# A change to a kernel

A Trainium2 kernel in raw Bass. Each change is traced through the code before it is run; then its result is given, and at the end why.

## The inputs

From the reference program:

~~~python
D_MODEL = 1024
BATCH = 1
SEQ = 1024
DEPTH = 1
D_MIX = D_MODEL
D_CONV = D_MIX // 2
CONV_GROUPS = 8
D_GLA = D_MIX - D_CONV
GLA_HEADS = 4
HEAD_V = D_GLA // GLA_HEADS
HEAD_K = HEAD_V // 2
D_GLA_K = GLA_HEADS * HEAD_K
GATE_RANK = 16
GATE_NORMALIZER = 16.0
CHUNK = 64
D_FF = 2816
CONV_WIDTH = 3
EPS = 1e-6
SPLIT_SIZES = (D_CONV, D_CONV, D_CONV,
               D_GLA_K, D_GLA_K, D_GLA, D_GLA,
               GATE_RANK, GATE_RANK)
D_IN = sum(SPLIT_SIZES)
N_MIXERS = 2
RMS_EPS = 1e-6
MLA_HEADS = 8
QK_NOPE_DIM = 128
QK_ROPE_DIM = 64
V_HEAD_DIM = 128
Q_LORA_RANK = 384
KV_LORA_RANK = 256
ROPE_THETA = 10000.0
Q_BLOCK = 128
MLA_WIDTH = MLA_HEADS * V_HEAD_DIM
MLA_QK_DIM = QK_NOPE_DIM + QK_ROPE_DIM
MLA_IN_WIDTH = Q_LORA_RANK + KV_LORA_RANK + QK_ROPE_DIM + MLA_WIDTH
HYENA_WIDTH = D_MODEL
HYENA_ORDER = 2
SHORT_CONV = 3
POS_EMB_DIM = 33
POS_BANDS = (POS_EMB_DIM - 1) // 2
FILTER_HIDDEN = 64
N_DIRS = 2
DECAY_TARGET = 1e-2
FAST_DECAY_PCT = 0.3
def setup_inputs(seed=0):
    out = dict(first_inputs(seed))
    for name, value in second_inputs(seed + 1).items():
        if name != "x":
            out[name + "_2"] = value
    return out
def setup_inputs(seed=0):
    import zlib
    import numpy as np
    out = dict(_drawn_inputs(seed))
    spreads = {}
    factors = {'gate_bias_fwd': 4.613,
     'gate_bias_bwd': 4.299,
     'l0_norm_2': 8.0,
     'l0_q_norm_2': 8.0,
     'l0_kv_norm_2': 8.0,
     'final_norm_2': 5.9}
    for name, (base, spread) in spreads.items():
        noise = np.random.default_rng([zlib.crc32(name.encode()), seed]).standard_normal(out[name].shape)
        drawn = base * np.exp(spread * noise) if base else spread * noise
        out[name] = jnp.asarray(drawn.astype(out[name].dtype))
    for name, factor in factors.items():
        out[name] = (out[name] * factor).astype(out[name].dtype)
    return out
~~~

## The kernel

This version passes the check below. Parts that the changes do not touch are left out, as marked.

~~~python
from contextlib import ExitStack
import concourse.bass as bass
from concourse import mybir
ACT = mybir.ActivationFunctionType
ALU = mybir.AluOpType
AX = mybir.AxisListType
F32 = mybir.dt.float32
F32R = mybir.dt.float32r
U8 = mybir.dt.uint8
P = 128
T = 1024
HT = 512
D = 1024
KT = D // P
# ... lines 15 to 28 left out
RING = 3
STG = 2
U_CONV = 13
U_OUT = 25
U_FF = 33
U_LOOP = U_FF + 4
U_L0 = 99
# ... lines 36 to 38 left out
C_PRE, C_POST, C_FPRE, C_FPOST, C_L0, C_FIN = (KT * n for n in range(6))
# ... lines 40 to 46 left out
def block_kernel(nc, xT, w_units, cols, w_gate, cos_t, sin_t, ident_t, mask_t, outT):
    ctx = ExitStack()
    with ctx:
        def sem(name):
            return ctx.enter_context(nc.semaphore(name))
# ... lines 52 to 63 left out
        ones = sb("ones", [P, P])
# ... lines 65 to 69 left out
        rstd = sb("rstd", [P, T])
        root = sb("root", [P, T])
        sq = sb("sq", [P, 2, T])
# ... lines 73 to 80 left out
        yo, = over(("yo", [P, KT, T], F32))
# ... lines 82 to 101 left out
        ah, al, cc, uu = over(("ah", [P, 4, T], F32R), ("al", [P, 4, T], F32R), ("cc", [P, 2, T], F32),
# ... lines 103 to 110 left out
        psum = ctx.enter_context(nc.psum_tensor("psum", [P, 8, HT], F32))
        def bank(n):
            return psum[:, n, :]
        def slot(n):
            return psum[:, 2 * n:2 * n + 2, :].rearrange("p a b -> p (a b)")
# ... lines 116 to 121 left out
        def chunk_kv(c):
            q = c // 2
            return bank(4 + 2 * (c % 2) + q // 4)[:, q % 4 * P:q % 4 * P + P]
        w_loaded = [sem(f"w_loaded{i}") for i in range(STG)]
        w_high, w_split = sem("w_high"), sem("w_split")
        unit_done = sem("unit_done")
        col_in, const_in, x_in = sem("col_in"), sem("const_in"), [sem(f"x_in{k}") for k in range(KT)]
        ones_set, m01_set, pad_set = sem("ones_set"), sem("m01_set"), sem("pad_set")
        mask_set = sem("mask_set")
        h_hi, h_lo, sq_ready, sq_used = sem("h_hi"), sem("h_lo"), sem("sq_ready"), sem("sq_used")
        root_ready, rstd_ready, evac = sem("root_ready"), sem("rstd_ready"), sem("evac")
        go_silu, spilled = sem("go_silu"), [sem(f"spilled{j}") for j in range(3)]
        gate_done, gate_fn, la_ready, cum_ready = sem("gate_done"), sem("gate_fn"), sem("la_ready"), sem("cum_ready")
        prod_ready, conv_mid, conv_sum = sem("prod_ready"), sem("conv_mid"), sem("conv_sum")
        ya_hi, ya_lo = sem("ya_hi"), sem("ya_lo")
        q_in, k_in, v_in, g_in = sem("q_in"), sem("k_in"), sem("v_in"), sem("g_in")
        exp_qk, to_last, exp_last, prep_done = sem("exp_qk"), sem("to_last"), sem("exp_last"), sem("prep_done")
        kout_ready = sem("kout_ready")
        kt_done, vt_done, kot_ready, vv_ready = sem("kt_done"), sem("vt_done"), sem("kot_ready"), sem("vv_ready")
# ... lines 141 to 147 stand in the diff
        down_done, down_evac = sem("down_done"), sem("down_evac")
        rope_in, rope_part, kp_sum, kp_hi, kp_lo = sem("rope_in"), sem("rope_part"), sem("kp_sum"), sem("kp_hi"), sem("kp_lo")
        csq_ready, cacc_step, csum_done, c_root, c_rstd = sem("csq_ready"), sem("cacc_step"), sem("csum_done"), sem("c_root"), sem("c_rstd")
        c_norm, c_hi, c_lo = sem("c_norm"), sem("c_hi"), sem("c_lo")
        gate_silu, gate_out = sem("gate_silu"), [sem(f"gate_out{j}") for j in range(3)]
        piece_done, piece_hi, piece_out = sem("piece_done"), sem("piece_hi"), sem("piece_out")
        qp_part, qp_sum, qp_hi, qp_lo = sem("qp_part"), sem("qp_sum"), sem("qp_hi"), sem("qp_lo")
        s_done, s_max, s_bias, s_exp = sem("s_done"), sem("s_max"), sem("s_bias"), sem("s_exp")
        s_inv, p_ready, t_done, pt_hi, pt_lo = sem("s_inv"), sem("p_ready"), sem("t_done"), sem("pt_hi"), sem("pt_lo")
        pv_done, og_ready = sem("pv_done"), sem("og_ready")
        gate_in, head_out = [sem(f"gate_in{g}") for g in range(2)], [sem(f"head_out{g}") for g in range(2)]
        o_in, oh_ready, ol_ready = [sem("o_in0"), sem("o_in1")], sem("oh_ready"), sem("ol_ready")
        res_in, half_done, y_scaled = [sem(f"res_in{m}") for m in range(KT)], sem("half_done"), sem("y_scaled")
        fin_half, out_half = sem("fin_half"), sem("out_half")
        fsq_ready, facc_step, fin_ready, out_done = sem("fsq_ready"), sem("facc_step"), sem("fin_ready"), sem("out_done")
# ... lines 163 to 166 left out
        PIECES = (
# ... lines 168 to 170 left out
        AHEAD = ("K0", "K1", "N0", "R0")
        PAIR = len(PIECES[0]) + len(PIECES[1])
        def pieces(pair, par, step, place, last):
            base, found = pair * PAIR + (len(AHEAD) + len(PIECES[0]) * par), []
# ... lines 175 to 183 left out
        def _(sync):
            def load(u, s, reuse):
                if reuse is not None:
                    sync.wait_ge(w_split, reuse)
# ... lines 188 to 196 left out
            for k in range(KT):
                sync.wait_ge(fin_half, k + 1)
                sync.dma_start(outT[k, :, 0:HT], y3[:, k, 0:HT]).then_inc(out_half, DMA)
            sync.wait_ge(out_half, KT * DMA)
        @block.gpsimd
        def _(pool):
            pool.memset(ones[:, :], 1.0)
# ... lines 204 to 211 left out
            def split(u, s, slot_, loaded, used):
                pool.wait_ge(w_loaded[s], loaded)
                if used is not None:
                    pool.wait_ge(unit_done, used)
                pool.tensor_tensor(wh[:, slot_], wstage[:, s], ones[:, :].unsqueeze(1).to_broadcast([P, 8, P]),
                                   ALU.mult).then_inc(w_high, 1)
                pool.wait_ge(w_high, u + 1)
                pool.tensor_tensor(wl[:, slot_], wstage[:, s], wh[:, slot_].bitcast(F32),
                                   ALU.subtract).then_inc(w_split, 1)
            for u in range(6):
                split(u, u % STG, u % RING, DMA * (u // STG + 1), u - RING + 1 if u >= RING else None)
            main = NU // 6
            with pool.Fori(1, main) as i:
                for j in range(6):
                    split(i * 6 + j, j % STG, j % RING, i * (3 * DMA) + DMA * (j // STG + 1),
# ... lines 227 to 233 stand in the diff
        @block.tensor
        def _(pe):
            SPLIT = ((wh, 0), (wh, 1), (wl, 0))
            def products(out, wslot, b, x, xk, start, stop):
                for n, (w, part) in enumerate(SPLIT):
                    for half in range(2):
                        t = slice(half * HT, half * HT + HT)
                        mm = pe.matmul(out[:, t], w[:, wslot, b, :], x[part][:, xk, t],
                                       start=start and n == 0, stop=stop and n == 2)
                return mm
            def unit(out, wslot, x):
                for k in range(KT):
                    mm = products(out, wslot, k, x, k, k == 0, k == KT - 1)
                mm.then_inc(unit_done, 1)
            def first_units(wslots, n):
                for k in range(KT):
                    pe.wait_ge(h_lo, n * KT + k + 1)
                    for j, wslot in enumerate(wslots):
                        mm = products(slot(j), wslot, k, (hh, hl), k, k == 0, k == KT - 1)
                        if k == KT - 1:
                            mm.then_inc(unit_done, 1)
                    pe.wait_ge(sq_ready, n * KT + k + 1)
                    sums(slot(3), sq[:, k % 2, :], k == 0, k == KT - 1).then_inc(sq_used, 1)
            def sums(out, x, start=True, stop=True):
                for half in range(2):
# ... lines 259 to 264 stand in the diff
            first_units((0,), 0)
            def spilled_units(i):
                for j in range(3):
                    pe.wait_ge(w_split, i * 3 + (j + 2))
                    if isinstance(i, int):
                        if j == 2:
                            pe.wait_ge(evac, 1)
                    else:
                        pe.wait_ge(evac, i * 3 + (j - 1))
                    unit(slot((1 + j) % 3), (1 + j) % 3, H)
# ... lines 275 to 278 left out
            for g in range(HEADS):
                pe.wait_ge(evac, 11 + g)
                for half in range(2):
                    t = slice(half * HT, half * HT + HT)
                    mm = pe.matmul(slot((13 + g) % 3)[:, t], wg[:, g, :], lr[:, t], start=True, stop=True)
                mm.then_inc(gate_done, 1)
            with pe.Fori(0, 4) as j:
                for r in range(3):
                    pe.wait_ge(w_split, j * 3 + (U_CONV + r + 1))
                    pe.wait_ge(evac, j * 3 + (15 + r))
                    unit(slot((17 + r) % 3), (U_CONV + r) % RING, H)
            def gla_scores(h):
# ... lines 291 to 294 left out
                else:
                    pe.wait_ge(evac, 29)
# ... lines 297 to 323 left out
            def gla_output(h):
# ... lines 325 to 329 left out
                for n in range(TT):
# ... lines 331 to 333 left out
                    for c in (2 * n, 2 * n + 1):
                        tok = slice(c * CH, (c + 1) * CH)
# ... lines 336 to 339 left out
                sums(slot(0), sq[:, 0, :]).then_inc(osum_done, 1)
# ... lines 341 to 345 left out
            Y = [((yah, yal), k) for k in range(4)] + [((ybh, ybl), k) for k in range(4)]
            def out_unit(m, wslot, pslot):
                pe.wait_ge(w_split, m + (U_OUT + 1))
                if not isinstance(m, int):
                    pe.wait_ge(evac, m + 27)
                for k, (x, xk) in enumerate(Y):
                    if isinstance(m, int) and m == 0:
                        if k == 0:
                            pe.wait_ge(ya_lo, 4)
                        if k >= 4:
                            pe.wait_ge(yb_lo, k - 3)
# ... lines 357 to 376 stand in the diff
                for m in range(KT):
                    if not isinstance(groups, int) or groups or m >= 2:
                        pe.wait_ge(down_evac, groups * KT + (m - 1))
                    for kk in range(2):
                        mm = products(slot(2 + m % 2), (wslot + kk) % RING, m, (ah, al), 2 * buf + kk,
                                      kk == 0, kk == 1)
                    if m < KT - 1:
                        mm.then_inc(down_done, 1)
                    else:
                        mm.then_inc(unit_done, 2)
            def ff_group(i, d, first):
# ... lines 388 to 409 stand in the diff
                if j >= 3:
                    pe.wait_ge(evac, 37 + j - 2)
                unit(slot(j % 3), j % RING, H)
            def gate_unit(m, r):
# ... lines 414 to 420 stand in the diff
                pe.wait_ge(cacc_step, (QT, CT)[n])
                if n:
                    pe.wait_ge(c_root, 1)
                sums(slot(3), acc[:, :]).then_inc(csum_done, 1)
# ... lines 425 to 427 left out
            pe.wait_ge(evac, 51)
            pe.wait_ge(c_lo, CT)
            pe.wait_ge(kp_lo, 1)
            def project(out, wslot, b0, tiles, half):
                t = slice(half * HT, half * HT + HT)
                for n, k in enumerate(tiles):
                    for m, (w, x) in enumerate(((wh, ch), (wh, cl), (wl, ch))):
# ... lines 435 to 437 left out
            def piece(number, kind, bk, out_before, pair, par):
                ahead = kind in AHEAD
                u = U_ATT + (1 if kind[0] == "V" else (2, 3)[par] if ahead else 2 * par)
                pe.wait_ge(w_split, pair * 3 + (u + 1))
# ... lines 442 to 515 left out
            def last_products(m, k, halves=(0, 1)):
                for n in range(3):
                    w, part = SPLIT[n]
# ... lines 519 to 523 left out
            def first_heads(m, ks):
                pe.wait_ge(w_split, U_LAST + m + 1)
# ... lines 526 to 528 left out
                if ks[-1] == KT - 1:
                    mm.then_inc(unit_done, 1)
# ... lines 531 to 544 left out
            for m in range(2, KT - 1):
                pe.wait_ge(w_split, U_LAST + m + 1)
                if m >= 3:
                    pe.wait_ge(evac, 51 + m - 2)
                for k in range(KT):
                    mm = last_products(m, k)
# ... lines 551 to 567 stand in the diff
            for k in range(KT):
                act.dma_start(xin[:, k, :], xT[k]).then_inc(x_in[k], DMA)
            act.dma_start(wg[:, :, :], w_gate).then_inc(const_in, DMA)
            act.dma_start(idn[:, :], ident_t).then_inc(const_in, DMA)
            act.dma_start(rstd[:, 0:2 * P], mask_t).then_inc(const_in, DMA)
            def high_and_square(src, gain, n, k):
                act.activation(hh[:, k, :], src, ACT.Copy, scale=col[:, gain + k:gain + k + 1]).then_inc(h_hi, 1)
                if n * KT + k >= 2:
                    act.wait_ge(sq_used, n * KT + k - 1)
# ... lines 577 to 582 stand in the diff
                high_and_square(xin[:, k, :], C_PRE, 0, k)
            act.wait_ge(sq_used, KT)
            act.wait_ge(ones_set, 1)
            take_root(root[:, :], slot(3), D, None, root_ready)
            def spills(i):
                for j in range(3):
                    act.wait_ge(evac, i * 3 + (j + 2))
# ... lines 590 to 595 left out
            act.wait_ge(rstd_ready, 1)
            for g in range(HEADS):
                z = sq[:, g % 2, :]
                act.wait_ge(evac, 14 + g)
                if g:
                    act.wait_ge(la_ready, g)
                act.activation(root[:, :], z, ACT.Abs).then_inc(gate_fn, 1)
                act.wait_ge(gate_fn, 3 * g + 1)
                act.activation(root[:, :], root[:, :], ACT.Exp, scale=-1.0).then_inc(gate_fn, 1)
                act.wait_ge(gate_fn, 3 * g + 2)
                act.activation(root[:, :], root[:, :], ACT.Ln, bias=1.0).then_inc(gate_fn, 1)
# ... lines 607 to 621 left out
            with act.Fori(0, 4) as j:
# ... lines 623 to 626 left out
                act.activation(yah[:, j, :], conv[:, :], ACT.Copy).then_inc(ya_hi, 1)
# ... lines 628 to 634 left out
            def decay_q(h):
                e1, e2 = ((qk0, qk1)[h % 2][:, n, :] for n in range(2))
                if h < 2:
                    act.wait_ge(unit_done, U_OUT)
                act.activation(e1, cum[:, h, :], ACT.Exp, scale=1 / 16)
                act.activation(e2, cum[:, h, :], ACT.Exp, scale=-1 / 16).then_inc(exp_qk, 1)
            def turned_kv(h):
# ... lines 642 to 644 left out
                act.activation(kot[:, :], slot(1), ACT.Copy).then_inc(kot_ready, 1)
# ... lines 646 to 649 left out
                act.activation(vv[:, h % 2, :], slot(1), ACT.Copy).then_inc(vv_ready, 1)
# ... lines 651 to 657 left out
            for h in range(HEADS):
# ... lines 659 to 665 left out
                act.activation(ty[:, :], slot(0), ACT.Copy)
                act.activation(sq[:, 0, :], slot(0), ACT.Square).then_inc(osq_ready, 1)
# ... lines 668 to 670 left out
                take_root(root[:, :], slot(0), P, None, oroot)
                act.wait_ge(o_norm, 3 * h + 3)
                act.activation(ybh[:, h, :], ty[:, :], ACT.Copy).then_inc(yb_hi, 1)
# ... lines 674 to 676 left out
                act.dma_start(xr[:, k, :], xT[k]).then_inc(xr_in[k], DMA)
            def out_tile(m, b):
                act.wait_ge(unit_done, m + (U_OUT + 1))
                act.activation(yo[:, m, :], slot((b + 1) % 3), ACT.Copy)
                if not isinstance(m, int) or m >= 2:
# ... lines 682 to 691 stand in the diff
                    act.dma_start(dest[k], yo[:, k, :]).then_inc(res_out, DMA)
                    if k + 2 < KT:
                        act.dma_start(xr[:, k % 2, :], source[k + 2]).then_inc(xr_in[k % 2], DMA)
                    high_and_square(yo[:, k, :], gain, n, k)
                act.wait_ge(sq_used, (n + 1) * KT)
                take_root(root[:, :], slot(3), D, None, root_ready)
            residual(1, C_FPRE, xT, resid1)
            def ff_pair(p, b):
                act.wait_ge(tap_sum, p * 6 + 3)
                act.activation(cc[:, 0, :], cc[:, 0, :], ACT.Silu).then_inc(act_silu, 1)
                act.wait_ge(a_mul, p + 1)
                act.activation(ah[:, b, :], cc[:, 1, :], ACT.Copy).then_inc(a_hi, 1)
            ff_pair(0, 0)
            ff_pair(1, 1)
            def ff_group(i, d, first):
                for j in range(2):
                    if not first:
                        act.wait_ge(unit_done, i * 12 + (U_LOOP + 6 * d - 6 + 0))
                    ff_pair(i * 4 + (2 * (1 + d) + j), 2 * ((1 + d) % 2) + j)
            ff_group(0, 0, True)
            ff_group(0, 1, False)
            with act.Fori(1, 5) as i:
                ff_group(i, 0, False)
                ff_group(i, 1, False)
# ... lines 716 to 728 stand in the diff
            act.wait_ge(kp_sum, 1)
            act.activation(kph[:, :], root[:, :], ACT.Copy).then_inc(kp_hi, 1)
            for n in range(CT):
                act.wait_ge(evac, 39 + n)
                if n >= 2:
                    act.wait_ge(cacc_step, n - 1)
                act.activation(sq[:, n % 2, :], cq[:, n, :], ACT.Square).then_inc(csq_ready, 1)
            def gate_tile(m, r):
                act.wait_ge(evac, m + 44)
# ... lines 738 to 740 left out
            for n in range(2):
# ... lines 742 to 745 left out
                take_root(root[:, :], slot(3), (QR, KVR)[n], None, c_root)
                for k in (range(QT), range(QT, CT))[n]:
# ... lines 748 to 750 left out
                    act.activation(ch[:, k, :], cq[:, k, :], ACT.Copy).then_inc(c_hi, 1)
# ... lines 752 to 755 left out
            def piece(number, kind, bk, out_before, pair, par):
                if kind[0] == "R":
                    g = int(kind[1])
                    act.wait_ge(qp_sum, pair * 4 + (2 * par + g + (3 if kind in AHEAD else 1)))
                    act.activation(qhi[:, :], rope[:, 0, :], ACT.Copy).then_inc(qp_hi, 1)
# ... lines 761 to 769 left out
                act.activation(out, bank(bk), ACT.Copy).then_inc(piece_hi, 1)
# ... lines 771 to 853 left out
            for g in range(2):
                t = slice(g * HT, g * HT + HT)
                act.wait_ge(og_ready, 2 * MH - 1 + g)
                act.activation(head_parts(7)[0][:, t], root[:, t], ACT.Copy).then_inc(oh_ready, 1)
# ... lines 858 to 860 left out
            for m in range(KT - 1):
                act.wait_ge(evac, 52 + m)
                if m >= 2:
                    act.wait_ge(facc_step, m - 1)
                act.activation(sq[:, m % 2, :], y3[:, m, :], ACT.Square).then_inc(fsq_ready, 1)
                act.activation(y3[:, m, :], y3[:, m, :], ACT.Copy,
                               scale=col[:, C_FIN + m:C_FIN + m + 1]).then_inc(y_scaled, 1)
            for half in range(2):
                t = slice(half * HT, half * HT + HT)
                act.wait_ge(evac, 51 + KT + half)
                act.wait_ge(facc_step, KT - 2)
# ... lines 872 to 879 stand in the diff
            act.wait_ge(out_done, KT * DMA)
        @block.vector
        def _(dve):
            f32 = lambda ap: ap.bitcast(F32)
            def inverse(n):
# ... lines 885 to 890 stand in the diff
                                         ALU.mult, ALU.subtract).then_inc(h_lo, 1)
            def scaled(out, src, signal):
                dve.tensor_tensor(out, src, rstd[0:out.shape[0], :], ALU.mult).then_inc(signal, 1)
            for k in range(KT):
                low_of(xin[:, k, :], C_PRE, 0, k)
            dve.wait_ge(const_in, 3 * DMA)
            for n in range(4):
                dve.tensor_copy(mask[:, :, n * P:(n + 1) * P],
                                rstd[:, 0:2 * P].rearrange("p (a b) -> p a b", a=2)).then_inc(mask_set, 1)
            dve.wait_ge(mask_set, 4)
            inverse(1)
            dve.wait_ge(unit_done, 1)
            scaled(lr[:, :], slot(0)[0:32, :], evac)
            dve.memset(prod[:, 0:1], 0.0)
            dve.memset(prod[:, T + 1:T + 2], 0.0).then_inc(pad_set, 1)
            def spills(i):
                for j in range(3):
                    dve.wait_ge(unit_done, i * 3 + (j + 2))
                    if not isinstance(i, int):
                        dve.wait_ge(spilled[j], i * DMA)
                    scaled(spill[:, j, :], slot((1 + j) % 3), evac)
# ... lines 912 to 915 left out
            for g in range(HEADS):
                z = sq[:, g % 2, :]
                dve.wait_ge(gate_done, g + 1)
                dve.tensor_scalar(z, slot((13 + g) % 3), col[:, C_BIAS + g:C_BIAS + g + 1], None,
                                  ALU.add).then_inc(evac, 1)
                dve.wait_ge(gate_fn, 3 * g + 3)
                dve.scalar_tensor_tensor(z, z, 0.0, root[:, :], ALU.min, ALU.subtract).then_inc(la_ready, 1)
                dve.wait_ge(la_ready, g + 1)
                dve.tensor_tensor_scan(cum[0:CH, g, :], m01[0:CH, :], z[0:CH, :], 0.0, ALU.mult,
                                       ALU.add).then_inc(cum_ready, 1)
                dve.tensor_tensor_scan(cum[CH:P, g, ::-1], m01[CH:P, ::-1], z[CH:P, ::-1], 0.0, ALU.mult,
                                       ALU.add).then_inc(cum_ready, 1)
            dve.wait_ge(pad_set, 1)
            with dve.Fori(0, 4) as j:
                tap = lambda n: col[:, bass.ds(j * 3 + (C_CA + n), 1)]
                dve.wait_ge(unit_done, j * 3 + (U_CONV + 1))
                scaled(gc[:, :], slot(2), evac)
                dve.wait_ge(unit_done, j * 3 + (U_CONV + 2))
                scaled(prod[:, 1:T + 1], slot(0), evac)
                dve.wait_ge(evac, j * 3 + 19)
# ... lines 936 to 976 left out
            def masked(h, s):
# ... lines 978 to 982 left out
                dve.copy_predicated(scb[:, :], mask[:, 1, :], bank(3)).then_inc(sc_masked, 1)
                dve.wait_ge(sc_masked, 2 * h + s + 1)
                dve.tensor_tensor(sc[:, s * HT:(s + 1) * HT], scf[:, :], scb[:, :], ALU.add).then_inc(sc_ready, 1)
            def states(h):
# ... lines 987 to 990 left out
                for n in range(NCH - 1):
                    for way, rows, c, to in ((0, slice(0, CH), n, n + 1),
# ... lines 993 to 995 left out
                        dve.scalar_tensor_tensor(spv[rows, to, :], spv[rows, c, :],
                                                 dec[rows, h % 2, c:c + 1], chunk_kv(c)[rows, :], ALU.mult,
                                                 ALU.add).then_inc(state_step, 1)
            def head_norm(h):
                dve.wait_ge(oroot, h + 1)
                dve.reciprocal(rstd[:, :], root[:, :]).then_inc(o_norm, 1)
                dve.wait_ge(o_norm, 3 * h + 1)
                dve.tensor_tensor(ty[:, :], ty[:, :], rstd[:, :], ALU.mult).then_inc(o_norm, 1)
# ... lines 1004 to 1023 left out
                    prepare_q(h + 2)
                head_norm(h)
            def add_squares(out, src, m, signal, count):
                if m == 0:
                    dve.tensor_copy(out, src).then_inc(signal, 1)
# ... lines 1029 to 1037 stand in the diff
                        c = (n - 1) * KT + k
                        dve.scalar_tensor_tensor(yo[:, k, :], yo[:, k, :], col[:, post + k:post + k + 1],
                                                 rstd[:, :], ALU.mult, ALU.mult).then_inc(res_scaled, 1)
                        dve.wait_ge(res_scaled, c + 1)
                        dve.wait_ge(xr_in[k % 2], DMA * (4 * (n - 1) + k // 2 + 1))
                        dve.tensor_tensor(yo[:, k, :], yo[:, k, :], xr[:, k % 2, :],
# ... lines 1044 to 1063 stand in the diff
                        dve.wait_ge(tap_sum, p * 6 + (3 * s + n // 2 + 1))
                        dve.scalar_tensor_tensor(cc[:, s, :], uu[:, s, n:n + T], tap(s, n), cc[:, s, :], ALU.mult,
                                                 ALU.add).then_inc(tap_sum, 1)
                between(0)
                dve.wait_ge(tap_sum, p * 6 + 6)
                dve.wait_ge(act_silu, p + 1)
                dve.tensor_tensor(cc[:, 1, :], cc[:, 1, :], cc[:, 0, :], ALU.mult).then_inc(a_mul, 1)
                between(1)
                dve.wait_ge(a_hi, p + 1)
# ... lines 1073 to 1079 stand in the diff
                else:
                    dve.wait_ge(unit_done, base + 2)
                dve.tensor_tensor(yo[:, m, :], yo[:, m, :], slot(2 + m % 2), ALU.add).then_inc(down_evac, 1)
            def ff_group(i, d):
                base = i * 12 + (U_LOOP + 6 * d)
                for j in range(2):
                    ff_pair(i * 4 + (2 * (1 + d) + j), 2 * ((1 + d) % 2) + j, base + 2 * j,
                            (lambda m: down(base + 4, i * 2 + d, m)) if j else nothing)
                for m in range(2, KT):
                    down(base + 4, i * 2 + d, m)
# ... lines 1090 to 1106 stand in the diff
                dve.tensor_tensor(tmp[64:P, :], src[0:64, :], sinv[0:64, :], ALU.mult).then_inc(parts, 1)
                dve.wait_ge(parts, count)
                dve.tensor_tensor(out, out, tmp, ALU.add).then_inc(signal, 1)
            dve.wait_ge(rope_in, 2 * DMA)
            dve.wait_ge(unit_done, U_L0 + 1)
            scaled(acc[:, :], slot(0), evac)
            dve.wait_ge(evac, 38)
            rotate(acc[:, :], cost[:, :], sint[:, :], root[:, :], sq[:, 0, :], rope_part, 1, kp_sum, qp_part)
            dve.wait_ge(kp_hi, 1)
            dve.tensor_tensor(kpl[:, :], root[:, :], f32(kph[:, :]), ALU.subtract).then_inc(kp_lo, 1)
            dve.wait_ge(kp_lo, 1)
            for n in range(CT):
                dve.wait_ge(unit_done, U_L0 + n + 2)
                scaled(cq[:, n, :], slot((1 + n) % 3), evac)
                dve.wait_ge(csq_ready, n + 1)
                if n in (0, QT):
                    if n:
                        dve.wait_ge(csum_done, 1)
                    dve.tensor_copy(acc[:, :], sq[:, n % 2, :]).then_inc(cacc_step, 1)
                else:
                    dve.wait_ge(cacc_step, n)
                    dve.tensor_tensor(acc[:, :], acc[:, :], sq[:, n % 2, :], ALU.add).then_inc(cacc_step, 1)
            def gate_tile(m):
                dve.wait_ge(unit_done, U_L0 + 7 + m)
# ... lines 1131 to 1134 left out
            for n in range(2):
                gate_tile(n)
                dve.wait_ge(c_root, n + 1)
                dve.reciprocal(root[:, :], root[:, :]).then_inc(c_rstd, 1)
                dve.wait_ge(c_rstd, n + 1)
                for k in (range(QT), range(QT, CT))[n]:
                    dve.scalar_tensor_tensor(cq[:, k, :], cq[:, k, :], col[:, C_CN + k:C_CN + k + 1],
                                             root[:, :], ALU.mult, ALU.mult).then_inc(c_norm, 1)
# ... lines 1143 to 1146 left out
            def low(dst, src, high_, count, wait, signal):
                dve.wait_ge(wait, count)
                dve.tensor_tensor(dst, src, f32(high_), ALU.subtract).then_inc(signal, 1)
            def piece(number, kind, bk, out_before, pair, par):
# ... lines 1151 to 1162 left out
                if kind[0] == "K":
                    part = slice(half * HT, half * HT + HT)
# ... lines 1165 to 1183 left out
            def inverse_sum(pair, par, n):
                c = pair * 16 + (8 * par + n)
                dve.wait_ge(s_exp, c + 1)
                dve.reciprocal(stat[:, n % 4, 3:4], stat[:, n % 4, 2:3]).then_inc(s_inv, 1)
# ... lines 1188 to 1191 left out
            def gated(pair, par, g):
# ... lines 1193 to 1196 left out
                dve.tensor_tensor(root[:, t], bank(6), rstd[:, t], ALU.mult).then_inc(og_ready, 1)
            def head_pair(pair, first, last):
                for par in range(2):
                    before = (pair, 0) if par else (pair - 1, 1)
                    for n in range(8):
# ... lines 1202 to 1210 left out
                        elif not (first and par == 0):
# ... lines 1212 to 1217 left out
            def head_low(k):
                low(head_parts(k)[1], sq[:, k % 2, :], head_parts(k)[0], k + 1, oh_ready, ol_ready)
            for number, kind in enumerate(AHEAD):
# ... lines 1221 to 1229 left out
            for g in range(2):
                if g:
                    gated(3, 1, 1)
                t = slice(g * HT, g * HT + HT)
                low(head_parts(7)[1][:, t], root[:, t], head_parts(7)[0][:, t], MH + g, oh_ready, ol_ready)
            for m in range(KT - 1):
# ... lines 1236 to 1255 stand in the diff
def _units(np, inputs):
    def up(w, cols):
        return w[:, cols].reshape(KT, P, P).transpose(1, 0, 2)
    def blocks(parts):
# ... lines 1260 to 1263 left out
    ranks = np.zeros((D, P), w.dtype)
# ... lines 1265 to 1348 left out
~~~

## The check

Each version is built for the chip and then run in the instruction-level simulator with its race detector on. The run must end, and the outputs must be finite and agree with the reference within bounds. A version can fail by a data race, a semaphore race, a deadlock, NaN or inf, wrong values, a read of memory that it has not written, or a refusal by the build. The simulator fills memory that was never written with NaN and refuses most reads of bytes that still belong to an earlier tile.

## Change 1, to the kernel above

~~~diff
--- before.py
+++ after.py
@@ -141,7 +141,8 @@
         kv_done, state_step, sc_done, sc_masked = sem("kv_done"), sem("state_step"), sem("sc_done"), sem("sc_masked")
         sc_ready, o_done, osq_ready, osum_done = sem("sc_ready"), sem("o_done"), sem("osq_ready"), sem("osum_done")
         oroot, o_norm, yb_hi, yb_lo = sem("oroot"), sem("o_norm"), sem("yb_hi"), sem("yb_lo")
-        acc_step, sum_done = sem("acc_step"), sem("sum_done")
+        acc_step, half_sum, half_root, half_rstd = sem("acc_step"), sem("half_sum"), sem("half_root"), sem("half_rstd")
+        half_tile = sem("half_tile")
         xr_in, res_scaled, res_ready, res_out = [sem("xr_in0"), sem("xr_in1")], sem("res_scaled"), sem("res_ready"), sem("res_out")
         yo_zero, up_evac, tap_sum = sem("yo_zero"), sem("up_evac"), sem("tap_sum")
         act_silu, a_mul, a_hi, a_lo = sem("act_silu"), sem("a_mul"), sem("a_hi"), sem("a_lo")
@@ -227,7 +228,7 @@
                           i * 6 + (j - RING + 1))
             for u in range(6 * main, NU):
                 split(u, u % STG, u % RING, DMA * (u // STG + 1), u - RING + 1)
-            pool.wait_ge(rstd_ready, 6)
+            pool.wait_ge(half_rstd, 5)
             for k in range(KT):
                 pool.wait_ge(y_scaled, k + 1)
                 pool.tensor_tensor(y3[:, k, 0:HT], y3[:, k, 0:HT], rstd[:, 0:HT], ALU.mult).then_inc(fin_half, 1)
@@ -259,6 +260,9 @@
                     t = slice(half * HT, half * HT + HT)
                     mm = pe.matmul(out[:, t], ones[:, :], x[:, t], start=start, stop=stop)
                 return mm
+            def sum_half(half, n):
+                pe.matmul(bank(n), ones[:, :], root[:, half * HT:half * HT + HT], start=True,
+                          stop=True).then_inc(half_sum, 1)
             H = (hh, hl)
             pe.wait_ge(ones_set, 1)
             pe.wait_ge(w_split, 1)
@@ -357,20 +361,32 @@
                     mm = products(slot(pslot), wslot, k, x, xk, k == 0, k == KT - 1)
                 mm.then_inc(unit_done, 1)
             out_unit(0, U_OUT % RING, 1)
-            out_unit(1, (U_OUT + 1) % RING, 2)
             with pe.Fori(0, 2) as i:
                 for r in range(3):
-                    out_unit(i * 3 + (2 + r), (U_OUT + 2 + r) % RING, r)
-            pe.wait_ge(acc_step, 8)
-            sums(slot(3), root[:, :]).then_inc(sum_done, 1)
+                    out_unit(i * 3 + (1 + r), (U_OUT + 1 + r) % RING, (2 + r) % 3)
+            pe.wait_ge(w_split, U_FF)
+            pe.wait_ge(evac, 27 + KT - 1)
+            for half in range(2):
+                t = slice(half * HT, half * HT + HT)
+                for k, (x, xk) in enumerate(Y):
+                    if half and k == KT // 2:
+                        pe.wait_ge(acc_step, KT)
+                        sum_half(0, 6)
+                    for n, (w, part) in enumerate(SPLIT):
+                        mm = pe.matmul(bank(4 + half), w[:, (U_FF - 1) % RING, k, :], x[part][:, xk, t],
+                                       start=k == 0 and n == 0, stop=k == KT - 1 and n == 2)
+                mm.then_inc(unit_done if half else half_done, 1)
+            pe.wait_ge(acc_step, KT + 1)
+            sum_half(1, 7)
             pe.wait_ge(w_split, U_FF + 2)
             pe.wait_ge(evac, 37)
-            pe.wait_ge(root_ready, 2)
+            pe.wait_ge(half_root, 2)
             first_units((U_FF % RING, (U_FF + 1) % RING), 1)
             for j in range(2, 4):
                 pe.wait_ge(w_split, U_FF + j + 1)
-                pe.wait_ge(up_evac, j - 1)
-                unit(slot(j % 2), (U_FF + j) % RING, H)
+                if j == 3:
+                    pe.wait_ge(root_ready, 2)
+                unit(slot(j), (U_FF + j) % RING, H)
             def down(base, buf, groups, wslot=(U_LOOP + 4) % RING):
                 pe.wait_ge(w_split, base + 2)
                 pe.wait_ge(a_lo, groups * 2 + 2)
@@ -388,22 +404,39 @@
                 base = i * 12 + (U_LOOP + 6 * d)
                 for j in range(4):
                     pe.wait_ge(w_split, base + (j + 1))
-                    pe.wait_ge(up_evac, i * 8 + (4 * (1 + d) + j - 1))
+                    pe.wait_ge(up_evac, j + 1 if first and j < 2 else i * 8 + (4 * (1 + d) + j - 1))
                     unit(slot(j % 2), (U_LOOP + j) % RING, H)
-                if first:
-                    pe.wait_ge(root_ready, 3)
                 down(base + 4, d % 2, i * 2 + d)
             ff_group(0, 0, True)
             ff_group(0, 1, False)
             with pe.Fori(1, 5) as i:
                 ff_group(i, 0, False)
                 ff_group(i, 1, False)
-            down(U_LOOP + 60, 0, 10, (U_LOOP + 60) % RING)
-            pe.wait_ge(acc_step, 16)
-            sums(slot(3), root[:, :]).then_inc(sum_done, 1)
+            pe.wait_ge(w_split, U_L0)
+            pe.wait_ge(a_lo, 22)
+            for half in range(2):
+                t = slice(half * HT, half * HT + HT)
+                for m in range(KT):
+                    if half and m == 3:
+                        pe.wait_ge(up_evac, 44)
+                        pe.wait_ge(acc_step, 2 * KT + 1)
+                        sum_half(0, 0)
+                    c = half * KT + m
+                    pe.wait_ge(down_evac, 10 * KT + (-1 if c < 2 else max(0, c - 3)))
+                    for kk in range(2):
+                        for n, (w, part) in enumerate(SPLIT):
+                            mm = pe.matmul(bank(4 + m % 4), w[:, (U_LOOP + 60 + kk) % RING, m, :],
+                                           (ah, al)[part][:, kk, t], start=kk == 0 and n == 0,
+                                           stop=kk == 1 and n == 2)
+                    if c < 2 * KT - 1:
+                        mm.then_inc(down_done, 1)
+                    else:
+                        mm.then_inc(unit_done, 2)
+            pe.wait_ge(acc_step, 3 * KT + 1)
+            sum_half(1, 1)
             pe.wait_ge(w_split, U_L0 + 2)
             pe.wait_ge(up_evac, 44)
-            pe.wait_ge(root_ready, 4)
+            pe.wait_ge(half_root, 4)
             first_units((0, 1), 2)
             for j in range(2, 6):
                 pe.wait_ge(w_split, U_L0 + j + 1)
@@ -414,7 +447,7 @@
                 pe.wait_ge(w_split, m + (U_L0 + 7))
                 pe.wait_ge(evac, m + 41)
                 unit(slot(r), r, H)
-            pe.wait_ge(root_ready, 5)
+            pe.wait_ge(root_ready, 3)
             for m in range(2):
                 gate_unit(m, m)
             for n in range(2):
@@ -551,17 +584,15 @@
                 mm.then_inc(unit_done, 1)
             pe.wait_ge(w_split, NU)
             pe.wait_ge(evac, 51 + KT - 3)
-            def last_sum(half):
-                t = slice(half * HT, half * HT + HT)
-                pe.wait_ge(facc_step, KT + half)
-                pe.matmul(slot(3)[:, t], ones[:, :], root[:, t], start=True, stop=True).then_inc(sum_done, 1)
             for half in range(2):
                 for k in range(KT):
-                    if half and k == KT - 2:
-                        last_sum(0)
+                    if half and k == KT // 2:
+                        pe.wait_ge(facc_step, KT)
+                        sum_half(0, 6)
                     mm = last_products(KT - 1, k, (half,))
                 mm.then_inc(half_done, 1)
-            last_sum(1)
+            pe.wait_ge(facc_step, KT + 1)
+            sum_half(1, 7)
         @block.scalar
         def _(act):
             act.dma_start(col[:, :], cols).then_inc(col_in, DMA)
@@ -577,6 +608,9 @@
                 act.activation(sq[:, k % 2, :], src, ACT.Square).then_inc(sq_ready, 1)
             def take_root(out, src, count, done, signal):
                 act.activation(out, src, ACT.Sqrt, bias=epsc[:, :], scale=1.0 / count).then_inc(signal, 1)
+            def half_roots(half, n, count):
+                act.wait_ge(half_sum, count)
+                take_root(root[:, half * HT:half * HT + HT], bank(n), D, None, half_root)
             act.wait_ge(col_in, DMA)
             for k in range(KT):
                 act.wait_ge(x_in[k], DMA)
@@ -682,10 +716,16 @@
                     act.wait_ge(acc_step, m - 1)
                 act.activation(sq[:, b % 2, :], slot((b + 1) % 3), ACT.Square).then_inc(evac, 1)
             act.wait_ge(yb_lo, HEADS)
-            for m in range(KT):
+            for m in range(KT - 1):
                 out_tile(m, m)
-            act.wait_ge(sum_done, 1)
-            take_root(root[:, :], slot(3), D, None, root_ready)
+            for half in range(2):
+                t = slice(half * HT, half * HT + HT)
+                act.wait_ge(*((unit_done, U_FF) if half else (half_done, 1)))
+                act.activation(yo[:, KT - 1, t], bank(4 + half), ACT.Copy)
+                if half == 0:
+                    act.wait_ge(acc_step, KT - 2)
+                act.activation(sq[:, 1, t], bank(4 + half), ACT.Square).then_inc(evac if half else half_tile, 1)
+                half_roots(half, 6 + half, half + 1)
             def residual(n, gain, source, dest):
                 for k in range(KT):
                     act.wait_ge(res_ready, (n - 1) * KT + k + 1)
@@ -716,13 +756,17 @@
             act.wait_ge(res_out, KT * DMA)
             for k in range(2):
                 act.dma_start(xr[:, k, :], resid1[k]).then_inc(xr_in[k], DMA)
-            for m in range(KT):
-                act.wait_ge(down_evac, 10 * KT + m + 1)
-                if m >= 2:
-                    act.wait_ge(acc_step, KT + m - 1)
-                act.activation(sq[:, m % 2, :], yo[:, m, :], ACT.Square).then_inc(fsq_ready, 1)
-            act.wait_ge(sum_done, 2)
-            take_root(root[:, :], slot(3), D, None, root_ready)
+            for half in range(2):
+                t = slice(half * HT, half * HT + HT)
+                for m in range(KT):
+                    c = half * KT + m
+                    if c == KT + 4:
+                        half_roots(0, 0, 3)
+                    act.wait_ge(down_evac, 10 * KT + c + 1)
+                    if m >= 2:
+                        act.wait_ge(acc_step, KT + c)
+                    act.activation(sq[:, m % 2, t], yo[:, m, t], ACT.Square).then_inc(fsq_ready, 1)
+            half_roots(1, 1, 4)
             act.dma_start(cost[:, :], cos_t).then_inc(rope_in, DMA)
             act.dma_start(sint[:, :], sin_t).then_inc(rope_in, DMA)
             residual(2, C_L0, resid1, resid2)
@@ -872,8 +916,7 @@
                 act.activation(sq[:, (KT - 1) % 2, t], y3[:, KT - 1, t], ACT.Square).then_inc(fsq_ready, 1)
                 act.activation(y3[:, KT - 1, t], y3[:, KT - 1, t], ACT.Copy,
                                scale=col[:, C_FIN + KT - 1:C_FIN + KT]).then_inc(y_scaled, 1)
-                act.wait_ge(sum_done, 3 + half)
-                take_root(root[:, t], slot(3)[:, t], D, None, root_ready)
+                half_roots(half, 6 + half, 5 + half)
             for k in range(KT):
                 act.wait_ge(fin_ready, k + 1)
                 act.dma_start(outT[k, :, HT:T], y3[:, k, HT:T]).then_inc(out_done, DMA)
@@ -885,6 +928,10 @@
                 dve.wait_ge(root_ready, n)
                 dve.reciprocal(rstd[:, :], root[:, :]).then_inc(rstd_ready, 1)
                 dve.wait_ge(rstd_ready, n)
+            def half_inverse(half, count):
+                dve.wait_ge(half_root, count)
+                t = slice(half * HT, half * HT + HT)
+                dve.reciprocal(rstd[:, t], root[:, t]).then_inc(half_rstd, 1)
             def low_of(src, gain, n, k):
                 dve.wait_ge(h_hi, n * KT + k + 1)
                 dve.scalar_tensor_tensor(hl[:, k, :], src, col[:, gain + k:gain + k + 1], f32(hh[:, k, :]),
@@ -1029,9 +1076,15 @@
                 else:
                     dve.wait_ge(signal, count)
                     dve.tensor_tensor(out, out, src, ALU.add).then_inc(signal, 1)
-            for m in range(KT):
+            for m in range(KT - 1):
                 dve.wait_ge(evac, 30 + m)
                 add_squares(root[:, :], sq[:, m % 2, :], m, acc_step, m)
+            dve.wait_ge(acc_step, KT - 1)
+            for half in range(2):
+                t = slice(half * HT, half * HT + HT)
+                dve.wait_ge(*((evac, 37) if half else (half_tile, 1)))
+                dve.tensor_tensor(root[:, t], root[:, t], sq[:, 1, t], ALU.add).then_inc(acc_step, 1)
+                half_inverse(half, 1 + half)
             def residual(n, post, gain):
                 for k in range(KT + 1):
                     if k < KT:
@@ -1044,20 +1097,20 @@
                                           ALU.add).then_inc(res_ready, 1)
                     if k:
                         low_of(yo[:, k - 1, :], gain, n, k - 1)
+            dve.wait_ge(half_rstd, 2)
+            residual(1, C_POST, C_FPRE)
             inverse(2)
-            residual(1, C_POST, C_FPRE)
-            inverse(3)
             dve.memset(uu[:, :, 0:1], 0.0)
             dve.memset(uu[:, :, T + 1:T + 2], 0.0).then_inc(pad_set, 1)
             dve.wait_ge(pad_set, 3)
             dve.wait_ge(res_out, KT * DMA)
             dve.memset(yo[:, :, :], 0.0).then_inc(yo_zero, 1)
             dve.wait_ge(yo_zero, 1)
-            def ff_pair(p, b, base, between):
+            def ff_pair(p, b, base, between, first=0):
                 tap = lambda s, n: col[:, bass.ds(p * 6 + (C_CF + 3 * s + n), 1)]
                 for s in range(2):
                     dve.wait_ge(unit_done, base + (s + 1))
-                    scaled(uu[:, s, 1:T + 1], slot(s), up_evac)
+                    scaled(uu[:, s, 1:T + 1], slot(first + s), up_evac)
                     dve.wait_ge(up_evac, p * 2 + (s + 1))
                     dve.tensor_scalar(cc[:, s, :], uu[:, s, 1:T + 1], tap(s, 1), None, ALU.mult).then_inc(tap_sum, 1)
                     for n in (0, 2):
@@ -1073,7 +1126,7 @@
                 dve.tensor_tensor(al[:, b, :], cc[:, 1, :], f32(ah[:, b, :]), ALU.subtract).then_inc(a_lo, 1)
             nothing = lambda m: None
             ff_pair(0, 0, U_FF, nothing)
-            ff_pair(1, 1, U_FF + 2, nothing)
+            ff_pair(1, 1, U_FF + 2, nothing, 2)
             def down(base, groups, m):
                 if m < KT - 1:
                     dve.wait_ge(down_done, groups * 7 + (m + 1))
@@ -1090,17 +1143,32 @@
             with dve.Fori(0, 5) as i:
                 ff_group(i, 0)
                 ff_group(i, 1)
-            for m in range(KT):
-                down(U_LOOP + 60, 10, m)
-            for m in range(KT):
-                dve.wait_ge(fsq_ready, m + 1)
+            def last_squares(c):
+                half, m = c // KT, c % KT
+                t = slice(half * HT, half * HT + HT)
+                dve.wait_ge(fsq_ready, c + 1)
                 if m:
-                    add_squares(root[:, :], sq[:, m % 2, :], m, acc_step, KT + m)
+                    dve.wait_ge(acc_step, KT + 1 + c)
+                    dve.tensor_tensor(root[:, t], root[:, t], sq[:, m % 2, t], ALU.add).then_inc(acc_step, 1)
                 else:
-                    dve.tensor_copy(root[:, :], sq[:, 0, :]).then_inc(acc_step, 1)
-            inverse(4)
+                    dve.tensor_copy(root[:, t], sq[:, 0, t]).then_inc(acc_step, 1)
+            for c in range(2 * KT):
+                half, m = c // KT, c % KT
+                t = slice(half * HT, half * HT + HT)
+                if c < 2 * KT - 1:
+                    dve.wait_ge(down_done, 70 + c + 1)
+                else:
+                    dve.wait_ge(unit_done, U_L0)
+                dve.tensor_tensor(yo[:, m, t], yo[:, m, t], bank(4 + m % 4), ALU.add).then_inc(down_evac, 1)
+                if c:
+                    last_squares(c - 1)
+                if c == KT + 5:
+                    half_inverse(0, 3)
+            last_squares(2 * KT - 1)
+            half_inverse(1, 4)
+            dve.wait_ge(half_rstd, 4)
             residual(2, C_FPOST, C_L0)
-            inverse(5)
+            inverse(3)
             def rotate(src, cosv, sinv, out, tmp, parts, count, signal, mid):
                 dve.tensor_tensor(out, src, cosv, ALU.mult).then_inc(mid, 1)
                 dve.tensor_tensor(tmp[0:64, :], src[64:P, :], sinv[64:P, :], ALU.mult)
@@ -1236,20 +1304,19 @@
                 dve.wait_ge(unit_done, U_LAST + m + 1)
                 dve.wait_ge(res_in[m], DMA)
                 dve.tensor_tensor(y3[:, m, :], slot(m % 3), res[:, m, :], ALU.add).then_inc(evac, 1)
-                dve.wait_ge(fsq_ready, KT + m + 1)
+                dve.wait_ge(fsq_ready, 2 * KT + m + 1)
                 add_squares(root[:, :], sq[:, m % 2, :], m, facc_step, m)
             dve.wait_ge(res_in[KT - 1], DMA)
             for half in range(2):
                 t = slice(half * HT, half * HT + HT)
-                dve.wait_ge(half_done, half + 1)
+                dve.wait_ge(half_done, half + 2)
                 dve.tensor_tensor(y3[:, KT - 1, t], slot((KT - 1) % 3)[:, t], res[:, KT - 1, t],
                                   ALU.add).then_inc(evac, 1)
-                dve.wait_ge(fsq_ready, 2 * KT + half)
+                dve.wait_ge(fsq_ready, 3 * KT + half)
                 dve.wait_ge(facc_step, KT - 1)
                 dve.tensor_tensor(root[:, t], root[:, t], sq[:, (KT - 1) % 2, t], ALU.add).then_inc(facc_step, 1)
-                dve.wait_ge(root_ready, 6 + half)
-                dve.reciprocal(rstd[:, t], root[:, t]).then_inc(rstd_ready, 1)
-            dve.wait_ge(rstd_ready, 7)
+                half_inverse(half, 5 + half)
+            dve.wait_ge(half_rstd, 6)
             for k in range(KT):
                 dve.wait_ge(y_scaled, k + 1 if k < KT - 1 else KT + 1)
                 dve.tensor_tensor(y3[:, k, HT:T], y3[:, k, HT:T], rstd[:, HT:T], ALU.mult).then_inc(fin_ready, 1)
~~~

### Trace

1. Hunks.
- Semaphores: `sum_done` goes; `half_sum`, `half_root`, `half_rstd`, `half_tile` are added.
- Pool: final wait becomes `half_rstd` 5.
- PE: `sum_half` writes `bank(n)` from half of `root`.
- PE output stage: unit 7 runs by halves into banks 4/5, sums into banks 6/7; FF units 2, 3 move to `slot(2)`, `slot(3)`.
- PE FF: new `up_evac` counts; last `down` runs by halves in banks 4..7, sums in banks 0/1.
- PE: `root_ready` 5 becomes 3; final sums use `sum_half`.
- ACT: `half_roots`; half tiles; half squares; final roots.
- DVE: `half_inverse`; half adds; `ff_pair(..., first)`; `last_squares`; renumbered `fsq_ready`, `half_done`.

2. Output units, PE. Old slots: m=0→1, 1→2, 2→0, so (m+1)%3. New loop: m=3i+1+r, slot (2+r)%3: m=1→2, 2→0, 3→1, 6→1. This matches ACT's `slot((b + 1) % 3)`. Weight slot (26+r)%3 equals (25+m)%3. `evac` is 29 before the tiles and tile m raises it to 30+m. Slot reuse by m needs tile m-3 done, m+27, which is the wait used. m=1 now waits for `evac` 28, reached before 29. Unit 7 is weight unit 32: `w_split` 33, ring (33-1)%3. `evac` 34 is tile 4, the last reader of slot 2 (banks 4, 5). All agree.

3. `unit_done`: m=0..6 bring it to 32, half 1 to 33 = `U_FF`. `half_done` gets 1 here, so the final waits `half + 2` fit. `evac`: tile 6 gives 36, the half-1 square gives 37.

4. `acc_step`: m=0..6 give 7, half 0 gives 8 = KT, half 1 gives 9. PE waits 8 and 9. ACT overwrites `sq[:, 1, t]` after `acc_step` 6, the add of tile 5, the last reader of `sq[:, 1]`. Does it deadlock? ACT half 0 waits `half_sum` 1; PE issues it mid half 1 after `acc_step` 8; DVE gives 8 after `half_tile` 1, raised before ACT's wait. ACT then waits `unit_done` 33, PE continues. DVE waits `half_root` 1, then `evac` 37. No cycle forms.

5. `root` halves: DVE add → `acc_step` → PE sum → `half_sum` → ACT root → `half_root` → DVE reciprocal. Each half is a full chain on disjoint columns. `yo[:, 7, t]` copies carry no increment, but the next ACT instruction does; the Trainium skill's "PSUM — Partial Sum Buffer" gives the ScalarE queue as strict FIFO, and `out_tile` has the same copy-then-square pair. DVE reads `yo` after `half_rstd` 2, downstream of both squares.

6. `first_units` n=1 writes slots 0, 1, 3 after `evac` 37 and `half_root` 2, so banks 6/7 have been read. ACT's later root into `root` follows `sq_used` 16, after `res_ready`, after `half_rstd` 2. `root_ready` is now 1, 2 (residual 1), 3 (residual 2), matching `inverse(2)`, `inverse(3)` and PE's 2 and 3.

7. FF start. Unit j=2 writes `slot(2)`, free since `evac` 37. j=3 writes `slot(3)` after `root_ready` 2. DVE reads them with `first=2`. First group: j=0 waits `up_evac` 1 (slot 0 read), j=1 waits 2; j=2 waits 5, j=3 waits 6, the reads of that group's own first two units. The first `down` (groups 0, m<2, no `down_evac` wait) writes slots 2, 3, read at `up_evac` 3, 4; the earlier PE waits for 5 and 6 cover both. The removed `root_ready` wait is replaced by the j==3 wait.

8. Last `down`. `w_split` 99 = 97+2; `a_lo` 22 = 10·2+2; buffer 0 gives `kk`. `down_evac` is 80 after ten groups. Group 9: m=6 in banks 4, 5 (count 79), m=7 in banks 6, 7 (80). New c=0, 1 use banks 4, 5 and wait 79; c=2, 3 use 6, 7 and wait 80; c=4 reuses bank 4 and waits 81, the read of c=0; c=15 waits 92, the read of c=11. `down_done` was 70, so c waits 71+c; c=15 raises `unit_done` 97→99. DVE reads bank c%4 while PE writes only other banks.

9. Squares. `acc_step` starts at 9; `last_squares(c)` makes it 10+c and waits 9+c, the previous add. ACT overwrites `sq[:, m % 2, t]` after c-2 is consumed, 8+c, as written. For c=0, 1 the earlier readers are PE sums of residual 1 (`sq_used` 16, waited by ACT); c=8, 9 write columns 512.., disjoint from half 0. Half 0 completes at 17 = 2·KT+1, half 1 at 25 = 3·KT+1. `fsq_ready` ends at 16, so the final waits 17+m, 24, 25 fit.

10. Cycle in this stage? PE at c=11 waits `acc_step` 17: DVE issues `last_squares(7)` in trip c=8, needing `down_done` 79 and `fsq_ready` 8, both given earlier. ACT at c=12 waits `half_sum` 3, issued at PE c=11. DVE at c=13 runs `last_squares(12)`, needing ACT c=12, which needs `down_evac` 93 from DVE c=12; then `half_root` 3 is already out. Banks 0, 1 are free at `up_evac` 44. The copies into `root` at c=0 and 8 follow `inverse(2)`'s own wait. `rstd[:, 0:HT]` is overwritten after the last `scaled`, which DVE waited on through `up_evac`. ACT's root on `root[0:HT]` follows PE's read, which follows 17. Nothing blocks.

11. `first_units((0, 1), 2)` writes slot 0 after `half_root` 4 (banks 0, 1 read). It writes slot 3 (banks 6, 7) after `h_lo` 17, which follows all `down_evac`. Unit j=2 onto slot 2 is behind the same wait.

12. Two DVE copies at c=0 and c=8 increment `acc_step` without a wait: `last_squares(8)` follows `last_squares(7)` on the same FIFO queue, one engine incrementing, so 17 can only mean c=0..7. The same holds for 8 and 9 in step 4. `half_done`, `half_sum` come from matmuls, which the page cited completes in program order.

13. Final stage. `sum_half(0, 6)` and `(1, 7)` equal the old `slot(3)[:, t]` banks, the first issued earlier, at k=4 behind `facc_step` 8. `half_sum` and `half_root` counts 5, 6; `half_rstd` 5 is the half-0 reciprocal for Pool, 6 for DVE. `last_products` is partly left out; its half-1 bank is DVE's `slot(1)[:, t]`, bank 3. Does ACT's `sq[:, 1, t]` write, after `facc_step` 6, stay ordered? It is unchanged. Any use of `rstd_ready` in the attention stage would be in left-out lines; the old totals (five `inverse` calls plus two) account for every count of 7, so no increment hides there.

14. Build: semaphores grow by four net, from roughly 140, against the 256 on the core, of which some are reserved. New instructions sit outside `Fori` bodies except int-conditioned counts; `first and j < 2` is plain Python. Each matmul writes one 512-column bank.

15. No fault is found. The riskiest new access is the rotation of banks 4..7 in the last `down`, closed by `pe.wait_ge(down_evac, 10 * KT + (-1 if c < 2 else max(0, c - 3)))`, with `slot(3)` reuse closed by `pe.wait_ge(root_ready, 2)`. The version is expected to pass.

Verdict before the run: it passes the check (chance of passing: 82 in 100).

### Result

The version passed the check.

## Why change 1 passed

A near version failed with a data race:

~~~text
PsumBankConflict: PSUM bank conflict (core 0): PE WRITE(psum) and the earlier DVE READ(psum) both use PSUM bank 6, partitions 0-31, and nothing orders them: the earlier instruction is DVE instruction #601 and engine PE is only synchronized with DVE instructions through #600.
Prior Instruction I-8439 : DVE TensorTensor wait:S[unit_done]>=R[DVE_tmp_8436] out=[dt.float32@yo_set+7168:[[8192, 128], [1, 1024]]] in=[dt.float32@yo_set+7168:[[8192, 128], [1, 1024]], dt.float32@psum_set+3072:[[4096, 128], [1, 1024]]] op=AluOpType.add  update:S[down_evac]++1
[cut]
~~~

From that version to this one:

~~~diff
--- before.py
+++ after.py
@@ -423,5 +423,5 @@
                         sum_half(0, 0)
                     c = half * KT + m
-                    pe.wait_ge(down_evac, 10 * KT + (c - 3 if c >= 2 else -1))
+                    pe.wait_ge(down_evac, 10 * KT + (-1 if c < 2 else max(0, c - 3)))
                     for kk in range(2):
                         for n, (w, part) in enumerate(SPLIT):
@@ -1310,5 +1310,5 @@
             for half in range(2):
                 t = slice(half * HT, half * HT + HT)
-                dve.wait_ge(half_done, half + 1)
+                dve.wait_ge(half_done, half + 2)
                 dve.tensor_tensor(y3[:, KT - 1, t], slot((KT - 1) % 3)[:, t], res[:, KT - 1, t],
                                   ALU.add).then_inc(evac, 1)
~~~

The place most open to a fault is the last `down`, rewritten by halves over `bank(4 + m % 4)`. Its first four trips reuse banks that the final looped group still owns. That group writes `slot(2 + m % 2)`, so m=6 sits in banks 4, 5 and m=7 in banks 6, 7. DVE's adds on them raise `down_evac` to 79 and 80 (72+7, 72+8). Trips c=0, 1 need 79, and trips c=2, 3 need 80.

The line `pe.wait_ge(down_evac, 10 * KT + (-1 if c < 2 else max(0, c - 3)))` gives 79, 79, 80, 80, 81 and so on.

The near version's `c - 3 if c >= 2 else -1` gives 79 at c=2, so nothing orders PE's write to bank 6 after DVE's m=7 add. The message names that read: it waits on `unit_done`, which only m=7 does. It writes `yo_set+7168` (7·1024) and reads `psum_set+3072` (6·512, bank 6). PE is synchronized through #600, one short of #601. The PE write is not printed; c=2 writes bank 6 and is the only trip whose count differs between the two versions. The second differing line, `half_done` `half + 1` against `half + 2`, lies in the final stage and is not what the message reports.

The rule is stated by the message and by the Trainium skill's "PSUM — Partial Sum Buffer": two engines on one bank × quadrant need a semaphore between them, or, where both are on it at once, the chip raises a collision error and the reader can get wrong data. This version on a chip: not run.

The trace in hindsight. Step 8 decided it: c=2, 3 on banks 6, 7 wait for 80, the count the near version missed.

Step 14 is false in "semaphores grow by four net": four are added and `sum_done` goes, so three. Step 8's "bank c%4" should read bank 4 + c%4.

Step 2's `evac` of 29 and step 13's banks in `last_products` and `rstd_ready` count rested partly on left-out lines. The pass settles these for the simulator only.

To carry over. When a looped matmul stage is re-cut from two-bank slots to a single-bank rotation, list for each of the first trips which earlier reader last used that bank and its semaphore count; a formula such as `c - 3` is right in the steady state and can fall one short at the start.
